# Two-layer trunk: attention, gated convolution, feed-forward, with cached sample attention

A Trainium2 kernel in Tile, and a series of changes to it. Each change is traced through the code, then its result is given.

The activations are eight tiles `x[k]` of 128 partitions by 640 columns: 512 prefill tokens and 8 samples of 16 tokens. The q, k, convolution and gate projections traced here run through `steps`, which takes eight weight tiles in stream order, with weights and operands already split into F32R `hi` and `lo` parts, and accumulates three products for each in an `acc` tile of two PSUM banks, of which there are two. `attention` works through prefill and sample attention mostly in one-bank `att` tiles (four slots) and calls `fill(n)` to resume the generator `stream`, which places the remaining projections, the convolutions and two gates between its own matmuls. In `attention`, PE keeps the written order under `manual_schedule`, while the other engines may be reordered within their dependencies. Those dependencies follow the written order of accesses, and a tile's slot is reused once every access to the earlier tile is done.

## The inputs

The reference program's inputs, by name, type and shape:

~~~text
x_prompt: float32 [1, 512, 1024]
x_sample: float32 [8, 16, 1024]
cache_k: float32 [2, 8, 256, 8, 64]
cache_v: float32 [2, 8, 256, 8, 64]
state_conv: float32 [2, 8, 2, 512]
norm_ffn1: float32 [2, 1024]
w_ffn1_gu: float32 [2, 1024, 5632]
w_ffn1_down: float32 [2, 2816, 1024]
norm_mix: float32 [2, 1024]
w_in: float32 [2, 1024, 5120]
b_gate: float32 [2, 2048]
w_conv: float32 [2, 3, 512]
rel_bias: float32 [2, 8, 257]
w_conv_out: float32 [2, 512, 1024]
w_attn_out: float32 [2, 512, 1024]
w_o: float32 [2, 1024, 1024]
norm_ffn2: float32 [2, 1024]
w_ffn2_gu: float32 [2, 1024, 5632]
w_ffn2_down: float32 [2, 2816, 1024]
norm_final: float32 [1024]
~~~

## The kernel

This version passes the check below. Parts that the changes do not touch are left out, as marked.

~~~python
from contextlib import ExitStack
import numpy as np
import concourse.bass as bass
import concourse.tile as tile
from concourse import mybir
from concourse._compat import with_exitstack
from concourse.masks import make_identity
F32 = mybir.dt.float32
F32R = mybir.dt.float32r
AF = mybir.ActivationFunctionType
ALU = mybir.AluOpType
PSUM = bass.MemoryType.PSUM
P = 128
D = 1024
L = 2
SEQ = 512
NB = 8
TS = 16
T = SEQ + NB * TS
HT = T // 2
PAST = 256
H = 8
HD = 64
AW = H * HD
CW = 512
FF = 2816
KT = D // P
FT = FF // P
FH = FT // 2
CT = CW // P
CHUNK = 64
CLIP = 128
CH = 1024
EPS = 1e-6
NEG = -1e30
USEG = 2 + TS
NP = KT // 2
NT = T // P
GP = 4
FFNS = {"a0": ((4, 2, 4, 4, 4, 4), 4), "b0": ((2, 4, 4, 4, 8), 0),
        "a1": ((2, 4, 4, 4, 4, 4), 0), "b1": ((2, 4, 4, 4, 5, 3), 0)}
PARTS = slice(0, 3 * P), slice(3 * P, T)
XT4, XN6, XT7, X21, X22, X11, XT5 = range(7)
UW = 2 + SEQ + NB * USEG
O_G1, O_GM, O_G2, O_GF = 0, L * KT, 2 * L * KT, 3 * L * KT
O_BG = O_GF + KT
O_WC = O_BG + L * 2 * KT
O_ST = O_WC + L * 3 * CT
NSM = O_ST + L * CT * NB * 2
# ... lines 50 to 63 left out
def mixer_order():
    out = [("g", m) for m in range(GP)] + [("co", m) for m in range(GP)]
    for b, name in enumerate(("co", "ao")):
        for m in range(0 if b else GP, KT, 2):
            out += [("gu", b * KT + m), (name, m), (name, m + 1)]
    return out + [("o", m) for m in range(KT)]
def kinds():
    out = []
    def plain(n):
        out.extend([8] * (n // 8) + [n % 8] * (n % 8 > 0))
# ... lines 74 to 101 left out
def two(ps):
    return ps[:, :, :HT]
def halves(t):
    return t.rearrange("p (a b) -> p a b", a=2)
@with_exitstack
def trunk(ctx: ExitStack, tc: tile.TileContext, xin, wst, small, pbias, samplebias, kcache, vcache,
          yout, ko, vo, co):
    nc = tc.nc
    PE, DVE, ACT, POOL, SP = nc.tensor, nc.vector, nc.scalar, nc.gpsimd, nc.sync
    cp = ctx.enter_context(tc.tile_pool(name="cp", bufs=1))
    xp = ctx.enter_context(tc.tile_pool(name="xp", bufs=1))
    hp = ctx.enter_context(tc.tile_pool(name="hp", bufs=KT))
    wp = ctx.enter_context(tc.tile_pool(name="wp", bufs=3))
    tp = ctx.enter_context(tc.tile_pool(name="tp", bufs=4))
    sp = ctx.enter_context(tc.tile_pool(name="sp", bufs=2))
    ps2 = ctx.enter_context(tc.tile_pool(name="ps2", bufs=2, space=PSUM))
    ps1 = ctx.enter_context(tc.tile_pool(name="ps1", bufs=4, space=PSUM))
    ORDERED = {mybir.EngineType.PE, mybir.EngineType.DVE, mybir.EngineType.Activation}
    def acc(name):
        return ps2.tile([P, 2, 512], F32, tag="acc", name=name)
    def att(name):
        return ps1.tile([P, 512], F32, tag="att", name=name)
    def tmp(name):
        return tp.tile([P, UW], F32, tag="t", name=name)[:, :T]
    def split(hi, lo, src):
        ACT.copy(hi, src)
        DVE.tensor_tensor(out=lo, in0=src, in1=hi.bitcast(F32), op=ALU.subtract)
# ... lines 129 to 137 left out
    raws, ready = [], []
    sums, pool = {}, [None]
    def load(i):
        while len(raws) <= i:
            n = len(raws)
            raw = wp.tile([P, CH], F32, tag="raw", name=f"raw{n}", bufs=3)
            raws.append(raw)
            SP.dma_start(raw, wst[n])
        return raws[i]
    def add(out, a, b):
        DVE.tensor_tensor(out=out, in0=a, in1=b, op=ALU.add)
# ... lines 149 to 151 left out
    def source(i):
        if i >= len(slabs):
            return None
        if i not in sources:
# ... lines 156 to 161 left out
            else:
                rb = load(n + 1)
                if arg == 1 and kind == "gu":
                    st = sums[n] = pool[0].tile([P, CH], F32, tag="s65", name=f"s65_{n}", bufs=1)
# ... lines 166 to 168 left out
                elif arg == 1:
                    flush()
                    st = sums[n] = att(f"s6_{n}")
                    add(ra[:, h1], ra[:, h1], rb[:, h1])
                    add(st, ra[:, h1], rb[:, h2])
                    add(rb[:, h1], rb[:, h1], rb[:, h2])
                    sources[i] = [(st, h1), (rb, h1)]
                elif arg == 2:
                    if kind == "gu":
                        add(ra[:, h1], ra[:, h1], rb[:, h1])
                    add(ra[:, h2], sums.pop(n)[:, h1], ra[:, h2])
                    sources[i] = [(ra, whole)]
                else:
# ... lines 182 to 184 left out
    def prep(i):
# ... lines 186 to 189 left out
        hi = wp.tile([P, CH], F32R, tag="whi", name=f"whi{i}", bufs=3)
        lo = wp.tile([P, CH], F32R, tag="wlo", name=f"wlo{i}", bufs=3)
# ... lines 192 to 198 left out
    def flush():
        for lo, src, hi in pending:
            DVE.tensor_tensor(out=lo, in0=src, in1=hi.bitcast(F32), op=ALU.subtract)
        pending.clear()
    used = [0]
    def slab(hold=False):
        flush()
        i = used[0]
        used[0] += 1
        while len(ready) < min(i + 2, len(slabs)):
            prep(len(ready))
            flush()
        prep(i + 2)
        if not hold:
            flush()
        return ready[i], slabs[i]
    def ahead():
        source(len(ready))
    def begin():
        prep(used[0] + 2)
    def quiet():
        used[0] += 1
        return ready[used[0] - 1]
    def chunk():
        return slab()[0]
    hold = [False]
    class Tiles:
        def __init__(self):
            self.cur = None
            self.at = self.n = 0
        def take(self):
            if self.at == self.n:
                self.cur, (kind, _, width) = slab(hold[0])
                assert kind == "plain"
                self.at, self.n = 0, width // P
            j = self.at
            self.at += 1
            return tuple(c[:, j * P : (j + 1) * P] for c in self.cur)
    tiles = Tiles()
    def steps(ps, ops, at=()):
        n = len(ops)
        for k, (xh, xl) in enumerate(ops):
            if k in at:
                at[k]()
            wh, wl = tiles.take()
            for j, (w, x) in enumerate(((wh, xh), (wh, xl), (wl, xh))):
                for a in range(2):
                    PE.matmul(ps[:, a, :HT], w, x[:, a * HT : (a + 1) * HT],
                              start=k == 0 and j == 0, stop=k == n - 1 and j == 2)
            yield
    def product(ps, ops, at=()):
        for _ in steps(ps, ops, at):
            pass
    def block(ps, s, half, ops, ks, start, stop):
        for kp in ks:
            w = [z[:, (half * NP + kp) * P : (half * NP + kp + 1) * P] for z in s]
            xh, xl = ops(kp)
            for j, (a, b) in enumerate(((w[0], xh), (w[0], xl), (w[1], xh))):
                PE.matmul(ps, a, b, start=start and kp == 0 and j == 0,
                          stop=stop and kp == NP - 1 and j == 2, skip_group_check=True)
    sm = cp.tile([P, NSM], F32, name="sm")
    ACT.dma_start(sm, small)
    ident = cp.tile([P, P], F32, name="ident")
    make_identity(nc, ident)
    ones = cp.tile([P, P], F32, name="ones")
    POOL.memset(ones, 1.0)
    epst = cp.tile([P, 1], F32, name="epst")
    POOL.memset(epst, EPS)
    early = cp.tile([P, 1], F32, name="early")
    less = cp.tile([P, L * KT], F32, name="less")
    POOL.tensor_scalar(out=less, in0=sm[:, O_GM : O_GM + L * KT], scalar1=-1.0, scalar2=None, op0=ALU.mult)
    x = [xp.tile([P, T], F32, name=f"x{k}") for k in range(KT)]
    for k in range(KT):
        SP.dma_start(x[k], xin[:, k, :])
        if k == 0:
            raws.append(wp.tile([P, CH], F32, tag="raw", name="raw0", bufs=3))
# ... lines 275 to 277 left out
    def norm(name, goff, ssum):
        out = []
        for k in range(KT):
            g = sm[:, goff + k : goff + k + 1]
            hi = hp.tile([P, T], F32R, tag="hhi", name=f"hhi{name}_{k}")
            lo = hp.tile([P, T], F32R, tag="hlo", name=f"hlo{name}_{k}")
            ACT.activation(hi, x[k], AF.Copy, scale=g)
            DVE.scalar_tensor_tensor(out=lo, in0=x[k], scalar=g, in1=hi.bitcast(F32),
                                     op0=ALU.mult, op1=ALU.subtract)
            out.append((hi, lo))
        for k in range(KT):
            if k == 0:
                ACT.activation(ssum, x[k], AF.Square)
            else:
                sq = tmp(f"sq{name}_{k}")
                ACT.activation(sq, x[k], AF.Square)
                DVE.tensor_tensor(out=ssum, in0=ssum, in1=sq, op=ALU.add)
        st = Stats(name)
        st.caps = sp.tile([P, T], F32, tag="rr", name=f"caps{name}", bufs=2)
        st.rr = sp.tile([P, T], F32, tag="rr", name=f"rr{name}", bufs=2)
        def sums():
            st.sums([ssum], att(f"nps{name}"))
            st.roots()
            st.turn(ssum, st.r)
        def spread():
            for a in range(2):
                c = slice(a * HT, (a + 1) * HT)
                ps = att(f"nbc{name}_{a}")[:, :HT]
                PE.matmul(ps, ones, ssum[:, c], start=True, stop=True)
                ACT.copy(st.rr[:, c], ps)
        return out, st, (sums, spread)
    class Stats:
        def __init__(self, name):
            self.name = name
            self.s = sp.tile([P, NT], F32, tag="nrms", name=f"nrms{name}", bufs=3)
            self.r = sp.tile([P, NT], F32, tag="ninv", name=f"ninv{name}", bufs=2)
        def sums(self, parts, ps):
            self.ps = ps
            for c in range(NT):
                for i, z in enumerate(parts):
                    PE.matmul(ps[:, c : c + 1], z[:, c * P : (c + 1) * P], ones[:, 0:1],
                              start=i == 0, stop=i == len(parts) - 1)
        def roots(self):
            ACT.activation(self.s, self.ps[:, :NT], AF.Sqrt, bias=epst[:, 0:1], scale=1.0 / D)
            DVE.reciprocal(self.r, self.s)
        def turn(self, out, r):
            n = out.shape[1] // P
            DVE.tensor_tensor(out=out.rearrange("p (c t) -> p c t", c=n),
                              in0=ident.unsqueeze(1).to_broadcast([P, n, P]),
                              in1=r.unsqueeze(2).to_broadcast([P, n, P]), op=ALU.mult)
    def scaled(out, ps, rr):
        DVE.tensor_tensor(out=halves(out), in0=two(ps), in1=halves(rr), op=ALU.mult)
    class Expand(Stats):
        def __init__(self, fp, name, goff, prev):
            super().__init__(name)
            self.fp, self.goff, self.prev = fp, goff, prev
            self.ssum = fp.tile([P, T], F32, tag="ssum", name=f"ssum{name}", bufs=1)
            self.rho = fp.tile([P, T], F32, tag="rho", name=f"rho{name}", bufs=1)
            self.ops, self.late = [], []
            self.sq = self.rest = self.rr = None
            self.known = False
        def final(self, m, square=True):
            kp, odd = divmod(m, 2)
            n = f"{self.name}_{kp}"
            if not odd:
                self.E = self.fp.tile([P, 3, HT], F32, name=f"xe{n}", tag="even", bufs=1)
                hi = self.fp.tile([P, 7, HT], F32R, name=f"xhi{n}", tag=f"xhi{kp}")
                lo = self.fp.tile([P, 7, HT], F32R, name=f"xlo{n}", tag=f"xlo{kp}")
                self.ops.append((hi, lo))
            else:
                O = self.fp.tile([P, 5, HT], F32, name=f"xo{n}", tag="odd", bufs=1)
            E = self.E
# ... lines 350 to 354 left out
            B = O[:, 3:5] if odd else E[:, 0:3:2]
# ... lines 356 to 374 left out
                def rest():
                    ACT.copy(hi[:, 0:3], O[:, 0:3])
                    self.late.append((lo[:, 0:3], O[:, 0:3], hi[:, 0:3]))
                    if end:
                        self.flush()
# ... lines 380 to 386 left out
        def flush(self):
            for lo, src, hi in self.late:
                DVE.tensor_tensor(out=lo, in0=src, in1=hi.bitcast(F32), op=ALU.subtract)
            self.late.clear()
        def weights(self, m):
            if m == KT - 3:
                source(used[0] + 3)
            elif m == KT - 1:
                self.flush()
                ahead()
                flush()
                begin()
        def square(self, m):
            if m == 0:
                ACT.activation(self.ssum, x[0], AF.Square)
            else:
                self.sq = tmp(f"sq{self.name}_{m}")
                ACT.activation(self.sq, x[m], AF.Square)
        def add(self):
            if self.sq is not None:
                add(self.ssum, self.ssum, self.sq)
            self.sq = None
        def total(self, ps):
            self.sums([self.ssum], ps)
        def root(self):
            ACT.activation(self.s, self.ps[:, :NT], AF.Sqrt, bias=epst[:, 0:1], scale=1.0 / D)
        def diagonal(self):
            DVE.reciprocal(self.r, self.s)
            if self.prev is not None:
                DVE.tensor_tensor(out=self.r, in0=self.r, in1=self.prev.s, op=ALU.mult)
            self.turn(self.ssum, self.r)
        def spread(self, ps):
            for a in range(2):
                c = slice(a * HT, (a + 1) * HT)
                PE.matmul(ps[a], ones, self.ssum[:, c], start=True, stop=True)
            for a in range(2):
                ACT.copy(self.rho[:, a * HT : (a + 1) * HT], ps[a])
            ACT.activation(early, epst, AF.Silu)
            self.known = True
        def inverse(self):
            self.rr = sp.tile([P, T], F32, tag="rr", name=f"rr{self.name}", bufs=2)
            DVE.tensor_tensor(out=self.rr, in0=self.rho, in1=self.prev.rr, op=ALU.mult)
    def opening(fp, name, goff, n, put, tails):
# ... lines 430 to 432 left out
        whi, wlo = (wp.tile([P, CH], F32R, tag=f"w{t}", name=f"w{t}0", bufs=3) for t in ("hi", "lo"))
        ready.append((whi, wlo))
        for k in range(KT):
            g = sm[:, goff + k : goff + k + 1]
            hi = hp.tile([P, T], F32R, tag="hhi", name=f"hhi{name}_{k}")
            lo = hp.tile([P, T], F32R, tag="hlo", name=f"hlo{name}_{k}")
# ... lines 439 to 451 left out
        def out(i):
# ... lines 453 to 461 left out
            u = tmp(f"u{name}_{j}") if j > 1 else sp.tile([P, T], F32, tag="rr", name=f"u{name}_{j}", bufs=2)
# ... lines 463 to 468 left out
        def begun():
            ex.total(att(f"nps{name}"))
            ex.root()
            ex.diagonal()
        at = {2: {4: begun}, 3: {1: lambda: ex.spread([att(f"nbc{name}_{a}")[:, :HT] for a in range(2)])}}
        for i in range(2 * n):
            ps.append(acc(f"po{name}_{i}"))
            product(ps[i], h, at.get(i, {}))
            if i > 1:
                out(i - 1)
# ... lines 479 to 503 left out
        def parts(j, u):
            hi = hp.tile([P, T], F32R, tag="hhi", name=f"ahi{name}_{j}")
            lo = hp.tile([P, T], F32R, tag="hlo", name=f"alo{name}_{j}")
            split(hi, lo, u)
            put(j, (hi, lo))
# ... lines 509 to 512 left out
    def gate_up(fp, n, ex, first, turned, tails, put, j):
        pa, pb, pc = (att(f"p{i}{n}")[:, :HT] for i in "abc")
        def cap(name):
            return fp.tile([P, HT], F32, tag="cap", name=f"{name}{n}", bufs=4)
        def mul(ps, s, half, x, ks, start, stop):
            block(ps, s, half, lambda kp: tuple(z[:, x] for z in ex.ops[kp]), ks, start, stop)
# ... lines 519 to 522 left out
        rho = ex.rho
        if first:
            new = not ex.known
            s0, s1 = quiet(), quiet()
# ... lines 527 to 538 left out
            if new:
                mul(pb, s0, 1, X21, most, True, True)
                mul(pa, s1, 0, XN6, most, False, True)
                mul(pb, s0, 1, X21, end, True, True)
                mul(pa, s1, 0, XN6, end, False, True)
            else:
                mul(pa, s1, 0, XN6, every, False, True)
                mul(pb, s0, 1, X21, every, True, True)
            ACT.copy(u2, pa)
            add(u[:, t1], pb, c1)
            for t in tails[2:]:
                t()
# ... lines 551 to 554 left out
            def third():
                mul(pc, s2, 1, X22, every, False, True)
                add(u[:, t2], pc, u2)
            if new:
                third()
                ex.total(acc(f"nps{n}")[:, 0])
                ex.root()
                ex.diagonal()
# ... lines 563 to 566 left out
            if new:
                nbc = acc(f"nbc{n}")
                ex.spread([nbc[:, a, :HT] for a in range(2)])
            DVE.tensor_tensor(out=g[:, t2], in0=g[:, t2], in1=rho[:, t2], op=ALU.mult)
            if not new:
# ... lines 572 to 575 left out
        else:
# ... lines 577 to 583 left out
            flush()
            mul(pb, s0, 1, X21, every, True, True)
            add(u[:, t1], pb, c1)
            s1 = slab(True)[0]
            flush()
# ... lines 589 to 606 left out
        def tail():
            begin()
            DVE.tensor_tensor(out=g, in0=g, in1=rho, op=ALU.mult)
            DVE.tensor_tensor(out=u, in0=u, in1=g, op=ALU.mult)
            flush()
            hi = hp.tile([P, T], F32R, tag="hhi", name=f"ahi{n}")
            lo = hp.tile([P, T], F32R, tag="hlo", name=f"alo{n}")
            split(hi, lo, u)
            put(j, (hi, lo))
            ahead()
        tails.append(tail)
        if first and turned:
            tails.append(ex.inverse)
    def ffn(name, fp, ex, goff, after, end=False):
# ... lines 621 to 627 left out
        for what, a in ffn_order(name):
# ... lines 629 to 644 left out
            for m, js in a:
                pd = acc(f"pd{name}_{js[0]}_{m}")
                product(pd, [act[j] for j in js])
                done = nxt and m == KT - 1
                if nxt:
# ... lines 650 to 660 left out
    def mixer(l, after):
        with tc.tile_pool(name=f"yp{l}", bufs=1, reuse_waits="tile") as yp:
            yas = yp.tile([P, CT, T], F32, name=f"ya{l}")
            h, st, stats = norm(f"m{l}", O_GM + l * KT, yas[:, 0, :])
            rr = st.rr
            ycs = [yp.tile([P, T], F32, name=f"yc{l}_{c}") for c in range(CT)]
            with tc.tile_pool(name=f"mp{l}", bufs=2, reuse_waits="tile") as mp:
                cn = mp.tile([P, CT, 2 * (1 + NB)], F32, name=f"cn{l}", bufs=1)
                gates = {}
                def gate(m, then=None):
                    for _ in gate_steps(m, then):
                        pass
                def gate_steps(m, then=None):
                    pg = acc(f"pgate{l}_{m}")
                    yield from steps(pg, h)
                    if then:
                        then()
                    gates[m] = tmp(f"g{l}_{m}")
                    scaled(gates[m], pg, rr)
                    sigmoid(gates[m], m)
                def sigmoid(g, m, scale=1.0):
                    bg = O_BG + l * 2 * KT + m
                    ACT.activation(g, g, AF.Sigmoid, bias=sm[:, bg : bg + 1], scale=scale)
                def others():
                    for c in range(CT):
                        yield from conv(l, c, h, rr, cn, ycs[c])
                    POOL.dma_start(co[l], cn)
                    for m in range(2):
                        yield from gate_steps(m)
                with tc.manual_schedule(engines={mybir.EngineType.PE}):
                    attention(l, h, st, stats, mp, yas, others())
            with tc.tile_pool(name=f"gp{l}", bufs=1, reuse_waits="tile") as gp, \
                 tc.manual_schedule(engines=ORDERED):
                hold[0] = True
                mo = outputs(l, gp, h, st, ycs, yas, gate, sigmoid, gates)
        ex = after(st)
        with tc.manual_schedule(engines=ORDERED):
            hold[0] = True
            for m in range(KT):
                po = acc(f"po{l}_{m}")
                product(po, mo)
                ex.weights(m)
                DVE.tensor_tensor(out=halves(x[m]), in0=two(po), in1=halves(x[m]), op=ALU.add)
                if m < KT - 1:
                    flush()
                ex.final(m)
        return ex
    def outputs(l, gp, h, st, ycs, yas, gate, sigmoid, gates):
        rr, t1, t2 = st.rr, slice(0, HT), slice(HT, T)
        spare = [gp.tile([P, 2, T], F32, name=f"mm{l}_{i}") for i in range(2)]
        mm = ycs + [spare[i // 2][:, i % 2] for i in range(CT)]
        ts = [tuple(gp.tile([P, 4, HT], F32R, name=f"t{i}{l}_{kp}") for i in ("hi", "lo"))
              for kp in range(NP)]
        A, B = (0, 1), (2, 3)
        def operands(kp, two):
            z = spare[kp % 2].rearrange("p a (b t) -> p (a b) t", b=2)
            (xe, ge), (xo, go) = ((x[k], O_GM + l * KT + k) for k in (2 * kp, 2 * kp + 1))
            ge, no, go = sm[:, ge : ge + 1], less[:, go - O_GM : go - O_GM + 1], sm[:, go : go + 1]
            if two is A:
                ACT.activation(z[:, 3], xe[:, t2], AF.Copy, scale=ge)
            for o, a, s, b in (((1, xe[:, t1], ge, 3), (0, xo[:, t2], no, 1)) if two is A else
                               ((2, xo[:, t2], go, 3), (3, xo[:, t1], no, 0))):
                DVE.scalar_tensor_tensor(out=z[:, o], in0=a, scalar=s, in1=z[:, b],
                                         op0=ALU.mult, op1=ALU.subtract)
            c = slice(two[0], two[1] + 1)
            ACT.copy(ts[kp][0][:, c], z[:, c])
        def rest(kp, two):
            z = spare[kp % 2].rearrange("p a (b t) -> p (a b) t", b=2)
            c = slice(two[0], two[1] + 1)
            DVE.tensor_tensor(out=ts[kp][1][:, c], in0=z[:, c], in1=ts[kp][0][:, c].bitcast(F32),
                              op=ALU.subtract)
        def halves_of_h(odd, c):
            return lambda kp: tuple(z[:, c] for z in h[2 * kp + odd])
        def made(i):
            return lambda kp: tuple(z[:, i] for z in ts[kp])
# ... lines 736 to 739 left out
        def gate_pair(m, then=None):
            n = f"{l}_{m}"
            pa, pb, pc = (att(f"q{i}{n}")[:, :HT] for i in "abc")
            u, g = gates[m], gates[m + 1] = tmp(f"g{n}"), tmp(f"g{n}_1")
            c5 = gp.tile([P, HT], F32, tag="cap", name=f"c5_{n}")
# ... lines 745 to 749 left out
            if then:
                then()
            block(pb, s0, 1, X21, every, True, True)
            add(u[:, t1], pb, c1)
            s1 = slab(True)[0]
            flush()
# ... lines 756 to 774 left out
        def parts(pool, tag, name, src):
            hi, lo = (pool.tile([P, T], F32R, tag=f"{tag}{i}", name=f"{name}{i}") for i in ("hi", "lo"))
            split(hi, lo, src)
            return hi, lo
        def out(m, y, then=None):
            py = acc(f"py{l}_{m}")
            product(py, y)
            if then:
                then()
# ... lines 784 to 791 left out
        def take(y, name, srcs):
            for c, src in enumerate(srcs):
                y.append(parts(gp, f"y{c}", f"{name}{l}_{c}", src))
        def give(ms):
            for m in ms:
                mo.append(parts(hp, "h", f"m{l}_{m}", mm[m]))
# ... lines 798 to 816 left out
            gate_pair(m, (lambda: take(ya, "ya", [yas[:, c, :] for c in range(CT)])) if m == KT else None)
            y = yc if m < KT else ya
            last = m == 2 * KT - 2
            out(m, y, (lambda: give(range(3))) if last else None)
            out(m + 1, y, (lambda: give(range(3, 6))) if last else None)
        give(range(6, KT))
        return mo
    def attention(l, h, norms, stats, mp, yas, others):
        rr = norms.rr
        npair = H // 2
        nt = T // P
        NQ = SEQ // P
        KS = PAST + TS
        bd = mp.tile([P, NB, npair, 2 * TS], F32, name=f"bd{l}", bufs=1)
        POOL.memset(bd, 0.0)
        ks = mp.tile([P, npair, NB * TS], F32, name=f"ks{l}", bufs=1)
        qa, ka = {}, {}
        def qproj(p):
            pq = acc(f"pq{l}_{p}")
            yield from steps(pq, h)
            t = qa[p] = mp.tile([P, T], F32, name=f"q{l}_{p}", tag="q")
            DVE.scalar_tensor_tensor(out=halves(t), in0=two(pq), scalar=HD ** -0.5,
                                     in1=halves(rr), op0=ALU.mult, op1=ALU.mult)
            for e in range(2):
                r = slice(e * HD, (e + 1) * HD)
                POOL.tensor_copy(bd[r, :, p, e * TS : (e + 1) * TS],
                                 t[r, SEQ:].rearrange("p (b t) -> p b t", b=NB))
        def kproj(p):
            pk = acc(f"pk{l}_{p}")
            yield from steps(pk, h, dict(zip((1, 6), stats)) if p == 0 else {})
            t = ka[p] = mp.tile([P, T], F32, name=f"k{l}_{p}", tag="k")
            scaled(t, pk, rr)
            POOL.dma_start(ko[l, :, p, :], t)
            POOL.tensor_copy(ks[:, p, :], t[:, SEQ:])
        def work():
            for p in range(1, npair):
                yield from qproj(p)
                yield from kproj(p)
            yield from others
        def fill(n):
            for _ in range(n):
                next(stream, None)
        first, second = qproj(0), kproj(0)
        for z in [first] * KT + [second] * (KT - 1) + [first, second, second]:
            next(z, None)
        stream = work()
        rc = norms.r
        pv = [att(f"pv{l}_{i}") for i in range(nt - 1)] + [acc(f"pv{l}_{nt - 1}")[:, 0]]
        for c in range(KT // 2):
            wh, wl = chunk()
            for kk in range(2):
                xh, xl = h[2 * c + kk]
                for t in range(nt):
                    for j, (w, xx) in enumerate(((wh, xh), (wh, xl), (wl, xh))):
                        PE.matmul(pv[t], xx[:, t * P : (t + 1) * P],
                                  w[:, kk * AW : (kk + 1) * AW],
                                  start=c == 0 and kk == 0 and j == 0,
                                  stop=c == KT // 2 - 1 and kk == 1 and j == 2)
        vs = []
        for t in range(nt):
            vt = mp.tile([P, AW], F32, name=f"v{l}_{t}", bufs=1)
            ACT.activation(vt, pv[t], AF.Copy, scale=rc[:, t : t + 1])
            POOL.dma_start(vo[l, t], vt)
            vs.append(vt)
        vnew = vs[NQ]
        offs = [sum(P * (i + 1) for i in range(n)) for n in range(NQ)]
        weights = {}
        def scores(p):
            heads = [2 * p + e for e in range(2)]
            bias, ss, st = [], [], []
            for hh in heads:
                n = f"{l}_{hh}"
                bias.append(mp.tile([P, SEQ], F32, name=f"bias{n}", tag="bias"))
                POOL.dma_start(bias[-1], pbias[l, hh])
                POOL.memset(bias[-1][0:CHUNK, SEQ - CHUNK :], NEG)
                ss.append(mp.tile([P, offs[-1] + SEQ], F32, name=f"s{n}", tag="s"))
                st.append(mp.tile([P, 4, NQ], F32, name=f"st{n}", tag="st"))
            for i in (0, NQ - 1, *range(1, NQ - 1)):
                w = (i + 1) * P
                if i == NQ - 1:
                    both = acc(f"pss{l}_{p}")
                    pss = [both[:, e, :w] for e in range(2)]
                else:
                    pss = [att(f"pss{l}_{hh}_{i}")[:, :w] for hh in heads]
                for e in range(2):
                    r = slice(e * HD, (e + 1) * HD)
# ... lines 903 to 909 left out
        def weigh(hh, s, st):
            softmax(s, st, [(offs[i], (i + 1) * P) for i in range(NQ)])
            weights[hh] = s
        def values(p):
            pt = [mp.tile([P, offs[-1] + SEQ], F32, name=f"pt{l}_{2 * p + e}", tag="pt") for e in range(2)]
            at = [sum(P * (NQ - i) for i in range(j)) for j in range(NQ)]
            def turn(j, e):
                w = (NQ - j) * P
                s = weights[2 * p + e]
                ptp = att(f"ptp{l}_{2 * p + e}_{j}")[:, :w]
                for i in range(j, NQ):
                    PE.transpose(ptp[:, (i - j) * P : (i - j + 1) * P],
                                 s[:, offs[i] + j * P : offs[i] + (j + 1) * P], ident)
                (ACT.copy if e else DVE.tensor_copy)(pt[e][:, at[j] : at[j] + w], ptp)
            for j in range(NQ):
                for e in range(2):
                    turn(j, e)
                if j % 2:
                    yield
            py = att(f"py{l}_{p}")
            for j in range(NQ):
                for e in range(2):
# ... lines 932 to 934 left out
            ACT.copy(yas[:, p, 0:SEQ], py)
            yield
        fill(4)
        for p in range(npair):
            scores(p)
            fill(12)
            vals = values(p)
            next(vals)
            fill(2)
            next(vals)
            fill(2)
            next(vals)
        sbias = mp.tile([P, KS], F32, name=f"sbias{l}", bufs=1)
        POOL.dma_start(sbias, samplebias[l])
        G = 4
        held, ptx = {}, [None]
        def sscores(b):
            n = f"{l}_{b}"
            kc = mp.tile([P, npair * KS], F32, name=f"kc{n}", tag="kc")
            kc = kc.rearrange("p (a k) -> p a k", a=npair)
            SP.dma_start(kc[:, :, :PAST], kcache[l, b])
            vraw = mp.tile([P, offs[-1] + SEQ], F32, name=f"vc{n}", tag="s")
            vraw = vraw[:, : 2 * AW].rearrange("p (a k) -> p a k", a=2)
            SP.dma_start(vraw, vcache[l, b])
            rows = slice(b * TS, (b + 1) * TS)
            vn = mp.tile([TS, AW], F32, name=f"vn{n}", tag="vn")
            SP.dma_start(vn, vnew[rows])
            POOL.tensor_copy(kc[:, :, PAST:], ks[:, :, rows])
            pss = att(f"spss{n}")[:, :KS]
            for p in range(npair):
                PE.matmul(pss[32 * p : 32 * p + 32], bd[:, b, p, :], kc[:, p, :],
                          start=True, stop=True)
            s = mp.tile([P, KS], F32, name=f"ss{n}", tag="ss")
            st = mp.tile([P, 4, NQ], F32, name=f"sst{n}", tag="st")
            DVE.tensor_tensor_reduce(out=s, in0=pss, in1=sbias, scale=1.0, scalar=NEG,
                                     op0=ALU.add, op1=ALU.max, accum_out=st[:, 0, 0:1])
            softmax(s, st, [(0, KS)], False)
            held[b] = s, st, vraw, vn
        def svalues(b):
            n = f"{l}_{b}"
            s, st, vraw, vn = held[b]
            ptp = att(f"sptp{n}")
            for j in range(2):
                PE.transpose(ptp[:, j * P : (j + 1) * P], s[:, j * P : (j + 1) * P], ident)
            PE.transpose(ptp[:TS, 2 * P : 3 * P], s[:, PAST:], ident)
            pt = mp.tile([P, 2, P], F32, name=f"spt{n}", tag="spt")
            pn = mp.tile([TS, P], F32, name=f"spn{n}", tag="spn")
            ACT.copy(pt, ptp[:, : 2 * P].rearrange("p (a b) -> p a b", a=2))
            DVE.tensor_copy(pn, ptp[:TS, 2 * P : 3 * P])
            yield
            pys = att(f"spy{n}")[:, :P]
            for j, (w, v) in enumerate(((pn, vn), (pt[:, 0], vraw[:, 0]), (pt[:, 1], vraw[:, 1]))):
                for p in range(npair):
                    r = slice(32 * p, 32 * p + 32)
                    PE.matmul(pys[r], w[:, r], v[:, p * P : (p + 1) * P], start=j == 0, stop=j == 2)
            yx = mp.tile([P, P], F32, name=f"yx{n}", tag="yx")
            ACT.activation(yx, pys, AF.Copy, scale=st[:, 3, 0:1])
            yield
            if b % G == 0:
                ptx[0] = att(f"ptx{n}")
            PE.transpose(ptx[0][:, (b % G) * P : (b % G + 1) * P], yx, ident)
            if b % G == G - 1:
                c0 = SEQ + (b + 1 - G) * TS
                for e in range(2):
                    r = slice(e * HD, (e + 1) * HD)
                    (ACT.copy if e else DVE.tensor_copy)(
                        yas[r, :, c0 : c0 + G * TS].rearrange("p a (b t) -> p a b t", b=G),
                        ptx[0][r].rearrange("p (b a e t) -> p a b e t", b=G, a=npair, e=2)[:, :, :, e, :])
        sscores(0)
        sscores(1)
        for b in range(NB):
            vals = svalues(b)
            fill(6 + b % 2)
            next(vals)
            fill(3)
            if b + 2 < NB:
                sscores(b + 2)
            next(vals)
            fill(2)
            next(vals, None)
        fill(KT * KT)
    def softmax(s, st, parts, whole=True):
        n = len(parts)
        DVE.tensor_scalar(out=st[:, 1, :n], in0=st[:, 0, :n], scalar1=-1.0, scalar2=None, op0=ALU.mult)
        for i, (o, w) in enumerate(parts):
            ACT.activation(s[:, o : o + w], s[:, o : o + w], AF.Exp, bias=st[:, 1, i : i + 1],
                           accum_out=st[:, 2, i : i + 1])
        DVE.reciprocal(st[:, 3, :n], st[:, 2, :n])
        for i, (o, w) in enumerate(parts if whole else ()):
            DVE.tensor_scalar(out=s[:, o : o + w], in0=s[:, o : o + w], scalar1=st[:, 3, i : i + 1],
                              scalar2=None, op0=ALU.mult)
    def conv(l, c, h, rr, cn, y):
        n = f"{l}_{c}"
        pc = acc(f"pc{n}")
        yield from steps(pc, h)
        ct = tmp(f"ct{n}")
        scaled(ct, pc, rr)
        pv = acc(f"pcv{n}")
        yield from steps(pv, h)
        vt = tmp(f"vt{n}")
        scaled(vt, pv, rr)
        u = tp.tile([P, UW], F32, name=f"u{n}", tag="t")
        us = u[:, 2 + SEQ :].rearrange("p (b t) -> p b t", b=NB)
        POOL.memset(u[:, 0:2], 0.0)
        o = O_ST + (l * CT + c) * NB * 2
        POOL.tensor_copy(us[:, :, 0:2], sm[:, o : o + NB * 2].rearrange("p (b t) -> p b t", b=NB))
        DVE.tensor_tensor(out=u[:, 2 : 2 + SEQ], in0=ct[:, :SEQ], in1=vt[:, :SEQ], op=ALU.mult)
        samp = lambda z: z[:, SEQ:].rearrange("p (b t) -> p b t", b=NB)
        DVE.tensor_tensor(out=us[:, :, 2:], in0=samp(ct), in1=samp(vt), op=ALU.mult)
        POOL.tensor_copy(cn[:, c, 0:2], u[:, SEQ : SEQ + 2])
        POOL.tensor_copy(cn[:, c, 2:].rearrange("p (b t) -> p b t", b=NB), us[:, :, TS:])
        wc = [sm[:, O_WC + (l * 3 + j) * CT + c :][:, 0:1] for j in range(3)]
        ACT.activation(y[:, :SEQ], u[:, 0:SEQ], AF.Copy, scale=wc[0])
        ACT.activation(samp(y), us[:, :, 0:TS], AF.Copy, scale=wc[0])
        for j in (1, 2):
            DVE.scalar_tensor_tensor(out=y[:, :SEQ], in0=u[:, j : j + SEQ], scalar=wc[j],
                                     in1=y[:, :SEQ], op0=ALU.mult, op1=ALU.add)
            DVE.scalar_tensor_tensor(out=samp(y), in0=us[:, :, j : j + TS], scalar=wc[j],
                                     in1=samp(y), op0=ALU.mult, op1=ALU.add)
        pb = acc(f"pb{n}")
        yield from steps(pb, h)
        bt = tmp(f"bt{n}")
        scaled(bt, pb, rr)
        DVE.tensor_tensor(out=y, in0=y, in1=bt, op=ALU.mult)
    class Final:
        def __init__(self):
            self.st = Stats("f")
            self.ssum = [pool[0].tile([P, c.stop - c.start], F32, tag=t, name=f"fsum{a}", bufs=1)
                         for a, (c, t) in enumerate(zip(PARTS, ("ssum", "rho")))]
        def all(self, ops):
            ws = [[tiles.take() for _ in ops] for m in range(KT)]
            flush()
            rr = sp.tile([P, PARTS[0].stop], F32, tag="rr", name="frr", bufs=2)
            A, B = PARTS
            for m in range(KT):
                self.product(0, m, ops, ws[m])
                self.take(0, m, m < KT - 1)
            ends = self.ssum[0], self.sq
            for m in range(KT):
                self.product(1, m, ops, ws[m])
                if m == 1:
                    self.ps = att("npsf0")[:, : A.stop // P]
                    for b in range(A.stop // P):
                        for i, z in enumerate(ends):
# ... lines 1079 to 1081 left out
                if m == 4:
                    ACT.copy(rr, self.spread(0))
                if m == 5:
                    self.ps = acc("npsf1")[:, :, 0]
                    self.add(self.ssum[1], True)
                if m > 4:
# ... lines 1088 to 1098 left out
            for k in range(6, KT):
                self.out(k, A, rr)
            ps = self.spread(1)
            for k in range(KT):
                self.out(k, B, ps)
        def product(self, a, m, ops, ws):
            n = PARTS[a].stop - PARTS[a].start
            self.pd = att(f"pdf{a}_{m}")[:, :n]
            for k, ((xh, xl), (wh, wl)) in enumerate(zip(ops, ws)):
                for j, (w, z) in enumerate(((wh, xh), (wh, xl), (wl, xh))):
                    PE.matmul(self.pd, w, z[:, PARTS[a]], start=k == 0 and j == 0,
                              stop=k == len(ops) - 1 and j == 2)
        def take(self, a, m, added):
            xm = x[m][:, PARTS[a]]
            DVE.scalar_tensor_tensor(out=xm, in0=self.pd, scalar=0.5, in1=xm, op0=ALU.mult, op1=ALU.add)
            self.sq = self.ssum[a] if m == 0 else tmp(f"sqf{a}_{m}")[:, : xm.shape[1]]
            ACT.activation(self.sq, xm, AF.Square)
            if m and added:
                add(self.ssum[a], self.ssum[a], self.sq)
        def add(self, z, start=False, stop=False):
            for b in range(2):
                PE.matmul(self.ps[:, b : b + 1], z[:, b * P : (b + 1) * P], ones[:, 0:1],
                          start=start, stop=stop)
        def root(self, a):
            cs = slice(PARTS[a].start // P, PARTS[a].stop // P)
            ACT.activation(self.st.s[:, cs], self.ps, AF.Sqrt,
                           bias=epst[:, 0:1], scale=1.0 / D)
        def turn(self, a):
            cs = slice(PARTS[a].start // P, PARTS[a].stop // P)
            DVE.reciprocal(self.st.r[:, cs], self.st.s[:, cs])
            self.st.turn(self.ssum[a], self.st.r[:, cs])
        def spread(self, a):
            ps = att(f"nbcf{a}")[:, : PARTS[a].stop - PARTS[a].start]
            PE.matmul(ps, ones, self.ssum[a], start=True, stop=True)
            return ps
        def out(self, k, c, rr):
            DVE.scalar_tensor_tensor(out=x[k][:, c], in0=x[k][:, c], scalar=sm[:, O_GF + k : O_GF + k + 1],
                                     in1=rr, op0=ALU.mult, op1=ALU.mult)
            (ACT if c == PARTS[1] and k % 2 else SP).dma_start(yout[:, k, c], x[k][:, c])
    fp = ExitStack()
    def open_pool(name):
        pool[0] = fp.enter_context(tc.tile_pool(name=name, bufs=1, reuse_waits="tile"))
# ... lines 1141 to 1147 left out
        def after(st):
            open_pool(f"fp{l}")
            return Expand(pool[0], f"b{l}", O_G2 + l * KT, st)
# ... lines 1151 to 1158 left out
def _cols(w):
    k, m = w.shape
    return w.reshape(k // P, P, m // P, P).transpose(2, 0, 1, 3)
def _stream(i):
    def chunks(tiles):
        if not tiles:
            return np.zeros((0, P, CH), np.float32)
        t = np.concatenate([z.reshape(-1, P, P) for z in tiles])
        t = np.concatenate([t, np.zeros((-len(t) % 8, P, P), t.dtype)])
        return t.reshape(-1, 8, P, P).transpose(0, 2, 1, 3).reshape(-1, P, CH)
    out = []
    for l in range(L):
# ... lines 1171 to 1195 left out
        B, C, V = _cols(B), _cols(C), _cols(V)
# ... lines 1197 to 1213 left out
    def cols(a):
        return a.reshape(-1, P).T
# ... lines 1216 to 1227 left out
_OUTS = {
# ... lines 1229 to 1233 left out
def kernel(**inputs):
    import concourse.bacc as _bacc
    from concourse.bass_utils import run_bass_kernel_spmd as _run
    nc = _bacc.Bacc("TRN2", target_bir_lowering=False, num_devices=1)
    arrays, args = {}, []
    for name, a in _layout(inputs).items():
        a = np.ascontiguousarray(a)
        arrays[f"in_{name}"] = a
        args.append(nc.dram_tensor(f"in_{name}", a.shape, mybir.dt.from_np(a.dtype), kind="ExternalInput").ap())
    for name, shape in _OUTS.items():
        args.append(nc.dram_tensor(f"out_{name}", shape, F32, kind="ExternalOutput").ap())
# ... lines 1245 to 1264 left out
~~~

## The check

Each version is built for the chip and then run in the instruction-level simulator with its race detector on. The run must end, and the outputs must be finite and agree with the reference within bounds. A version can fail by a data race (a PSUM bank conflict among them), a semaphore race, a deadlock, NaN or inf, wrong values, a read of memory that it has not written, or a refusal by the build. The simulator fills memory that was never written with NaN and refuses most reads of bytes that still belong to an earlier tile. Tile gives a tile its slot at its first write; tiles of one tag take their slots in the order in which the code first writes them, while other ready work may be reordered; a deadlock over slots is found when the kernel is built.

## Change 1, to the kernel above

~~~diff
--- before.py
+++ after.py
@@ -245,7 +245,8 @@
                 for a in range(2):
                     PE.matmul(ps[:, a, :HT], w, x[:, a * HT : (a + 1) * HT],
                               start=k == 0 and j == 0, stop=k == n - 1 and j == 2)
-            yield
+            if k < n - 1:
+                yield
     def product(ps, ops, at=()):
         for _ in steps(ps, ops, at):
             pass
@@ -295,17 +296,16 @@
         st = Stats(name)
         st.caps = sp.tile([P, T], F32, tag="rr", name=f"caps{name}", bufs=2)
         st.rr = sp.tile([P, T], F32, tag="rr", name=f"rr{name}", bufs=2)
-        def sums():
+        def stats():
             st.sums([ssum], att(f"nps{name}"))
             st.roots()
             st.turn(ssum, st.r)
-        def spread():
             for a in range(2):
                 c = slice(a * HT, (a + 1) * HT)
                 ps = att(f"nbc{name}_{a}")[:, :HT]
                 PE.matmul(ps, ones, ssum[:, c], start=True, stop=True)
                 ACT.copy(st.rr[:, c], ps)
-        return out, st, (sums, spread)
+        return out, st, stats
     class Stats:
         def __init__(self, name):
             self.name = name
@@ -687,6 +687,7 @@
                     POOL.dma_start(co[l], cn)
                     for m in range(2):
                         yield from gate_steps(m)
+                        yield
                 with tc.manual_schedule(engines={mybir.EngineType.PE}):
                     attention(l, h, st, stats, mp, yas, others())
             with tc.tile_pool(name=f"gp{l}", bufs=1, reuse_waits="tile") as gp, \
@@ -833,7 +834,7 @@
         qa, ka = {}, {}
         def qproj(p):
             pq = acc(f"pq{l}_{p}")
-            yield from steps(pq, h)
+            yield from steps(pq, h, {5: stats} if p == 0 else {})
             t = qa[p] = mp.tile([P, T], F32, name=f"q{l}_{p}", tag="q")
             DVE.scalar_tensor_tensor(out=halves(t), in0=two(pq), scalar=HD ** -0.5,
                                      in1=halves(rr), op0=ALU.mult, op1=ALU.mult)
@@ -841,13 +842,15 @@
                 r = slice(e * HD, (e + 1) * HD)
                 POOL.tensor_copy(bd[r, :, p, e * TS : (e + 1) * TS],
                                  t[r, SEQ:].rearrange("p (b t) -> p b t", b=NB))
+            yield
         def kproj(p):
             pk = acc(f"pk{l}_{p}")
-            yield from steps(pk, h, dict(zip((1, 6), stats)) if p == 0 else {})
+            yield from steps(pk, h)
             t = ka[p] = mp.tile([P, T], F32, name=f"k{l}_{p}", tag="k")
             scaled(t, pk, rr)
             POOL.dma_start(ko[l, :, p, :], t)
             POOL.tensor_copy(ks[:, p, :], t[:, SEQ:])
+            yield
         def work():
             for p in range(1, npair):
                 yield from qproj(p)
@@ -856,12 +859,14 @@
         def fill(n):
             for _ in range(n):
                 next(stream, None)
-        first, second = qproj(0), kproj(0)
-        for z in [first] * KT + [second] * (KT - 1) + [first, second, second]:
-            next(z, None)
+        for _ in qproj(0):
+            pass
+        for _ in kproj(0):
+            pass
         stream = work()
         rc = norms.r
-        pv = [att(f"pv{l}_{i}") for i in range(nt - 1)] + [acc(f"pv{l}_{nt - 1}")[:, 0]]
+        pv2 = [acc(f"pv{l}_{i}") for i in range(2)]
+        pv = [pv2[t // 2][:, t % 2, :] for t in range(4)] + [att(f"pv{l}_4")]
         for c in range(KT // 2):
             wh, wl = chunk()
             for kk in range(2):
@@ -1004,12 +1009,12 @@
         sscores(1)
         for b in range(NB):
             vals = svalues(b)
-            fill(6 + b % 2)
+            fill(7 + b % 2)
             next(vals)
-            fill(3)
+            fill(2)
+            next(vals)
             if b + 2 < NB:
                 sscores(b + 2)
-            next(vals)
             fill(2)
             next(vals, None)
         fill(KT * KT)
@@ -1029,6 +1034,7 @@
         yield from steps(pc, h)
         ct = tmp(f"ct{n}")
         scaled(ct, pc, rr)
+        yield
         pv = acc(f"pcv{n}")
         yield from steps(pv, h)
         vt = tmp(f"vt{n}")
@@ -1051,11 +1057,13 @@
                                      in1=y[:, :SEQ], op0=ALU.mult, op1=ALU.add)
             DVE.scalar_tensor_tensor(out=samp(y), in0=us[:, :, j : j + TS], scalar=wc[j],
                                      in1=samp(y), op0=ALU.mult, op1=ALU.add)
+        yield
         pb = acc(f"pb{n}")
         yield from steps(pb, h)
         bt = tmp(f"bt{n}")
         scaled(bt, pb, rr)
         DVE.tensor_tensor(out=y, in0=y, in1=bt, op=ALU.mult)
+        yield
     class Final:
         def __init__(self):
             self.st = Stats("f")
~~~

The change runs each projection's epilogue in the resumption that issues its last matmuls, merges the statistics into `stats` inside `qproj(0)`, places four `pv` tiles in two `acc` tiles, and moves `sscores(b + 2)`. Two things are to be checked: whether `rr` is written before `qproj(0)`'s epilogue reads it, and whether the `acc` and `att` slots that `pv` and the sample steps need come free under PE's order.

`steps` has no pause after k = 7, so `qproj(0)`'s epilogue follows its last matmuls directly. With `{5: stats}`, `stats` is called before the matmuls of k = 5 and ends in two `ACT.copy(st.rr[:, c], ps)`, covering columns 0–319 and 320–639. The `DVE.scalar_tensor_tensor` with `in1=halves(rr)` is written after k = 7, so all of `rr` has a write ahead of it.

`pq` and `pk` hold both `acc` slots when `pv` starts. Each has one DVE reader, needing `rr` and no later matmul, so both come free. Each of `pv[0]` to `pv[3]` is 512 fp32, one bank. The Trainium skill's PSUM page says a starting matmul clears bits only over its own 2 KiB bank, so the groups stay apart. `pv[4]` needs one of four `att` slots. The ACT readers that write `vt` need no matmul after those of `pv`, so these slots come free again for `stream` and `scores`.

In the sample loop `ptx` keeps one `att` slot, leaving three. `sscores(b + 2)` follows the `next(vals)` that emits `yx`, the last reader of `st` for b, so the reduction that frees its `pss` waits on no later matmul. `ptp` and `pys` are read by ACT and DVE alone.

Verdict: it passes the check.

Result: the version passed the check.

## Change 2, on top of change 1

~~~diff
--- before.py
+++ after.py
@@ -1036,7 +1036,7 @@
         scaled(ct, pc, rr)
         yield
         pv = acc(f"pcv{n}")
-        yield from steps(pv, h)
+        product(pv, h)
         vt = tmp(f"vt{n}")
         scaled(vt, pv, rr)
         u = tp.tile([P, UW], F32, name=f"u{n}", tag="t")
@@ -1059,7 +1059,7 @@
                                      in1=samp(y), op0=ALU.mult, op1=ALU.add)
         yield
         pb = acc(f"pb{n}")
-        yield from steps(pb, h)
+        product(pb, h)
         bt = tmp(f"bt{n}")
         scaled(bt, pb, rr)
         DVE.tensor_tensor(out=y, in0=y, in1=bt, op=ALU.mult)
~~~

The change issues the `pv` and `pb` matmuls of `conv` through `product`, each as one uninterrupted run, so `conv` yields fewer times and `stream` ends earlier. Two things are to be checked: whether `tiles.take()` still hands each projection its weights in stream order, and whether the `acc` and `t` slots used by `conv` and the two gates are released without waiting on later PE work.

`product` drains the same `steps`, with one `tiles.take()` per step and eight per projection. The only other consumer of slabs in `attention` is `chunk()`, whose four calls precede the first resumption of `stream` by `fill(4)`. All later takes come from that one generator, so they run q, k for pairs 1 to 3, then `pc`, `pv`, `pb` per `c`, then the gates, wherever the pauses lie. `conv` now pauses 8 + 1 + 1 = 10 times, so `stream` pauses 48 + 40 + 16 = 104 times and ends within the 160 resumptions before `fill(KT * KT)`; further `next(stream, None)` calls do nothing.

Attention's last `acc` tile after its `pv` is `both` in `scores(3)`, placed after 52 resumptions, four steps into `conv`'s first `pc`. From there `acc` serves `stream` alone. Each such tile has one DVE reader, `scaled`, written right after its last matmul.

`ct`, `vt`, `u` and `bt` fill the four `t` slots. Their readers are DVE, ACT and POOL instructions of the same `conv`, so no slot waits on PE work after that `conv`. The two gates then keep two slots, and attention writes no further `t` tile.

Verdict: it passes the check.

Result: the version passed the check.

## Change 3, to the kernel above

~~~diff
--- before.py
+++ after.py
@@ -1051,11 +1051,13 @@
                                      in1=y[:, :SEQ], op0=ALU.mult, op1=ALU.add)
             DVE.scalar_tensor_tensor(out=samp(y), in0=us[:, :, j : j + TS], scalar=wc[j],
                                      in1=samp(y), op0=ALU.mult, op1=ALU.add)
+        yield
         pb = acc(f"pb{n}")
         yield from steps(pb, h)
         bt = tmp(f"bt{n}")
         scaled(bt, pb, rr)
         DVE.tensor_tensor(out=y, in0=y, in1=bt, op=ALU.mult)
+        yield
     class Final:
         def __init__(self):
             self.st = Stats("f")
~~~

The change adds two yields to `conv`, one before `pb` is allocated and one after the final multiply into `y`, so the same instructions spread over more `fill` steps. Two things are to be checked: whether the `fill` calls, ending with `fill(KT * KT)`, still exhaust `stream` before `attention` returns, and whether tiles held across the new yields keep their slots without blocking PE's order.

`steps` pauses eight times per projection. `work` therefore has 3 × 16 = 48 pauses for q and k, each `conv` now has 24 + 2 = 26, and the two gates have 16: 48 + 104 + 16 = 168, so the 169th resumption ends `stream`. The fills give 4 + 4 × 16 = 68 in the pair loop and 4 × 11 + 4 × 12 = 92 in the sample loop, 160 together. The nine left over fit in `fill(KT * KT)`, which offers 64, so both gates are complete when `attention` returns.

The first new pause is reached at resumption 48 + 8 + 8 + 1 = 65. `scores(3)`, the last code in `attention` that takes an `acc` tile, comes after 52, so nothing outside `stream` asks for `acc` across the new pauses. When `pb` starts, `scaled(ct, pc, rr)` and `scaled(vt, pv, rr)`, the readers of this `conv`'s earlier `acc` tiles, are already written. The next `pc` and `pv` find `scaled(vt, pv, rr)` and `scaled(bt, pb, rr)` written too.

Of the `t` tiles, `ct`, `vt` and `u` occupy three of four slots at the first pause and `bt` takes the fourth. All their readers are on DVE, ACT and POOL and are written before the next `ct`, so PE is never waited on in a circle.

Verdict: it passes the check.

Result: the version passed the check.

## Change 4, on top of change 3

~~~diff
--- before.py
+++ after.py
@@ -1029,6 +1029,7 @@
         yield from steps(pc, h)
         ct = tmp(f"ct{n}")
         scaled(ct, pc, rr)
+        yield
         pv = acc(f"pcv{n}")
         yield from steps(pv, h)
         vt = tmp(f"vt{n}")
@@ -1051,13 +1052,11 @@
                                      in1=y[:, :SEQ], op0=ALU.mult, op1=ALU.add)
             DVE.scalar_tensor_tensor(out=samp(y), in0=us[:, :, j : j + TS], scalar=wc[j],
                                      in1=samp(y), op0=ALU.mult, op1=ALU.add)
-        yield
         pb = acc(f"pb{n}")
         yield from steps(pb, h)
         bt = tmp(f"bt{n}")
         scaled(bt, pb, rr)
         DVE.tensor_tensor(out=y, in0=y, in1=bt, op=ALU.mult)
-        yield
     class Final:
         def __init__(self):
             self.st = Stats("f")
~~~

The change moves the pause points in `conv`: one yield is added after `scaled(ct, pc, rr)`, and the yields before `pb` and after the last multiply are removed. Two things are to be checked: whether `ct` and `pc` hold and release their `t` and `acc` slots properly across the new yield, and whether the `fill` calls still run every `conv` and gate to its end.

`scaled(ct, pc, rr)` is the only reader of `pc`, and it is written before the new pause. It needs `pc`'s finished matmuls and `rr`, nothing later on PE. `pcv` can therefore always get an `acc` slot, `pc`'s own if no other, when the next resumption writes its first matmul. `pb` in turn finds both `scaled(ct, pc, rr)` and `scaled(vt, pv, rr)` written before it.

`ct` stays live until the two DVE multiplies into `u`, as it must through the eight pauses of `pv` in any case. The code that `attention` runs between resumptions takes its SBUF tiles from `mp`, never tag `"t"`, so during `attention` the four `t` slots serve only `ct`, `vt`, `u`, `bt` and the gates. All readers of the previous `conv`'s four are written before the next `ct` and run on DVE, ACT or POOL.

For the counts, `conv` pauses 8 + 1 + 8 + 8 = 25 times. `stream` has 48 + 100 + 16 = 164 pauses and ends in resumption 165. The pair and sample loops give 68 + 92 = 160, and `fill(KT * KT)` supplies the other five out of 64, so every `conv` and gate finishes.

Verdict: it passes the check.

Result: the version passed the check.

## Change 5, on top of change 3

~~~diff
--- before.py
+++ after.py
@@ -245,7 +245,8 @@
                 for a in range(2):
                     PE.matmul(ps[:, a, :HT], w, x[:, a * HT : (a + 1) * HT],
                               start=k == 0 and j == 0, stop=k == n - 1 and j == 2)
-            yield
+            if k < n - 1:
+                yield
     def product(ps, ops, at=()):
         for _ in steps(ps, ops, at):
             pass
@@ -687,6 +688,7 @@
                     POOL.dma_start(co[l], cn)
                     for m in range(2):
                         yield from gate_steps(m)
+                        yield
                 with tc.manual_schedule(engines={mybir.EngineType.PE}):
                     attention(l, h, st, stats, mp, yas, others())
             with tc.tile_pool(name=f"gp{l}", bufs=1, reuse_waits="tile") as gp, \
@@ -841,6 +843,7 @@
                 r = slice(e * HD, (e + 1) * HD)
                 POOL.tensor_copy(bd[r, :, p, e * TS : (e + 1) * TS],
                                  t[r, SEQ:].rearrange("p (b t) -> p b t", b=NB))
+            yield
         def kproj(p):
             pk = acc(f"pk{l}_{p}")
             yield from steps(pk, h, dict(zip((1, 6), stats)) if p == 0 else {})
@@ -848,6 +851,7 @@
             scaled(t, pk, rr)
             POOL.dma_start(ko[l, :, p, :], t)
             POOL.tensor_copy(ks[:, p, :], t[:, SEQ:])
+            yield
         def work():
             for p in range(1, npair):
                 yield from qproj(p)
@@ -1029,6 +1033,7 @@
         yield from steps(pc, h)
         ct = tmp(f"ct{n}")
         scaled(ct, pc, rr)
+        yield
         pv = acc(f"pcv{n}")
         yield from steps(pv, h)
         vt = tmp(f"vt{n}")
~~~

The change drops the yield after the last matmuls in `steps` and adds yields after the epilogues of `qproj`, `kproj`, the first `conv` product and the gates, leaving the opening `first`/`second` schedule as it was. Two things are to be checked: whether `spread` writes `rr` before `qproj(0)`'s epilogue reads it, and whether `scores(p)` finds `qa[p]` and `ka[p]` complete under the new yield counts.

The opening schedule resumes `first` KT = 8 times before `second` starts. `steps` now pauses only for `k < n - 1`, seven times, so the eighth resumption issues the matmuls of k = 7 and runs on into the epilogue, the `DVE.scalar_tensor_tensor` with `in1=halves(rr)`. `rr` is `st.rr`, written by the two `ACT.copy(st.rr[:, c], ps)` in `spread`. `kproj(0)` calls `spread` at its k = 6, in the seventh resumption of `second`, which comes after that read.

Dependencies follow the written order, so the multiply waits for no write of `rr`. A tile gets its slot at its first write, so `rr` owns no bytes yet. Tag `"rr"` has two slots, and `opening` puts its `u{name}_{j}` tiles for j up to 1 under the same tag, so the read lands on bytes of an earlier tile. On a chip too, the queries of pair 0 would be scaled by stale data.

The other place holds: q and k still take eight resumptions each, `kproj(p)`'s epilogue falls in resumption 16p for p = 1 to 3, and `scores(p)` comes after 4 + 16p.

Verdict: it reads memory that it has not written, or goes out of bounds.

Result: the version read memory that it had not written, or went out of bounds.

~~~text
RuntimeError: Attempt to read data for sbuf tensor rrm0_4491 (id: 532) accessed memory that's potentially conflicting with
  - ua0_0_369 (line 463, id: 63)
~~~
